# A change to a kernel

A Trainium2 kernel in Tile. Each change is traced through the code before it is run; then its result is given, and at the end why.

## The inputs

From the reference program:

~~~python
D_MODEL = 1024
BATCH = 1
SEQ = 1024
DEPTH = 1
MEM_LEN = 256
N_HEADS_MLA = 8
QK_NOPE_DIM = 64
QK_ROPE_DIM = 32
QK_HEAD_DIM = QK_NOPE_DIM + QK_ROPE_DIM
V_HEAD_DIM = 64
Q_LORA_RANK = 3 * D_MODEL // 8
KV_LORA_RANK = D_MODEL // 4
MLA_WIDTH = N_HEADS_MLA * V_HEAD_DIM
CONV_WIDTH = D_MODEL // 2
CONV_K = 3
N_HEADS_MEM = 4
MEM_HEAD_DIM = 128
MEM_WIDTH = N_HEADS_MEM * MEM_HEAD_DIM
N_BRANCH = 3
ROPE_BASE = 10000.0
Q_BLOCK = 128
EPS = 1e-6
IN_SIZES = (Q_LORA_RANK, KV_LORA_RANK, QK_ROPE_DIM,
            CONV_WIDTH, CONV_WIDTH, CONV_WIDTH,
            MEM_WIDTH,
            MLA_WIDTH, CONV_WIDTH, MEM_WIDTH,
            N_BRANCH * D_MODEL)
IN_WIDTH = sum(IN_SIZES)
kernel_name = 'hybrid_mla_shortconv_memxattn_encoder'
_drawn_inputs = setup_inputs
def setup_inputs(seed: int = 0) -> dict:
    key = jax.random.key(seed)
    ks = jax.random.split(key, 24)
    def nrm(k, shape, scale):
        return jax.random.normal(k, shape, jnp.float32) * scale
    def gain(k, shape):
        return 1.0 + 0.1 * jax.random.normal(k, shape, jnp.float32)
    x = nrm(ks[0], (BATCH, SEQ, D_MODEL), 1.0)
    mem = nrm(ks[1], (BATCH, MEM_LEN, D_MODEL), 1.0)
    offset = jax.random.randint(ks[2], (BATCH, 1), 0, 1024, dtype=jnp.int32)
    positions = jnp.arange(SEQ, dtype=jnp.int32)[None, :] + offset
    return {
        'x': x,
        'mem': mem,
        'positions': positions,
        'norm_g': gain(ks[3], (DEPTH, D_MODEL)),
        'w_in': nrm(ks[4], (DEPTH, D_MODEL, IN_WIDTH), D_MODEL ** -0.5),
        'b_gate': nrm(ks[5], (DEPTH, N_BRANCH * D_MODEL), 0.1),
        'q_norm_g': gain(ks[6], (DEPTH, Q_LORA_RANK)),
        'w_uq': nrm(ks[7], (DEPTH, Q_LORA_RANK, N_HEADS_MLA * QK_HEAD_DIM), Q_LORA_RANK ** -0.5),
        'kv_norm_g': gain(ks[8], (DEPTH, KV_LORA_RANK)),
        'w_ukv': nrm(ks[9], (DEPTH, KV_LORA_RANK, N_HEADS_MLA * (QK_NOPE_DIM + V_HEAD_DIM)), KV_LORA_RANK ** -0.5),
        'q_head_g': gain(ks[10], (DEPTH, QK_HEAD_DIM)),
        'k_head_g': gain(ks[11], (DEPTH, QK_HEAD_DIM)),
        'conv_w': nrm(ks[12], (DEPTH, CONV_K, CONV_WIDTH), CONV_K ** -0.5),
        'conv_b': nrm(ks[13], (DEPTH, CONV_WIDTH), 0.1),
        'mem_norm_g': gain(ks[14], (DEPTH, D_MODEL)),
        'w_mkv': nrm(ks[15], (DEPTH, D_MODEL, 2 * MEM_WIDTH), D_MODEL ** -0.5),
        'mem_q_g': gain(ks[16], (DEPTH, MEM_HEAD_DIM)),
        'mem_k_g': gain(ks[17], (DEPTH, MEM_HEAD_DIM)),
        'w_br_attn': nrm(ks[18], (DEPTH, MLA_WIDTH, D_MODEL), MLA_WIDTH ** -0.5),
        'w_br_conv': nrm(ks[19], (DEPTH, CONV_WIDTH, D_MODEL), CONV_WIDTH ** -0.5),
        'w_br_mem': nrm(ks[20], (DEPTH, MEM_WIDTH, D_MODEL), MEM_WIDTH ** -0.5),
        'w_out': nrm(ks[21], (DEPTH, D_MODEL, D_MODEL), D_MODEL ** -0.5),
    }
def setup_inputs(seed=0):
    import zlib
    import numpy as np
    out = dict(_drawn_inputs(seed))
    spreads = {}
    factors = {'b_gate': 4.716,
     'q_norm_g': 8.0,
     'kv_norm_g': 8.0,
     'q_head_g': 8.0,
     'k_head_g': 8.0,
     'mem_norm_g': 8.0,
     'mem_q_g': 8.0,
     'mem_k_g': 8.0,
     'conv_b': 6.672}
    for name, (base, spread) in spreads.items():
        noise = np.random.default_rng([zlib.crc32(name.encode()), seed]).standard_normal(out[name].shape)
        drawn = base * np.exp(spread * noise) if base else spread * noise
        out[name] = __import__('jax').numpy.asarray(drawn.astype(out[name].dtype))
    for name, factor in factors.items():
        out[name] = (out[name] * factor).astype(out[name].dtype)
    return out
~~~

## The kernel

This version passes the check below. Parts that the changes do not touch are left out, as marked.

~~~python
from contextlib import ExitStack
import numpy as np
import concourse.bass as bass
import concourse.tile as tile
from concourse import mybir
from concourse.masks import make_identity
F32 = mybir.dt.float32
F32R = mybir.dt.float32r
I32 = mybir.dt.int32
U16 = mybir.dt.uint16
AF = mybir.ActivationFunctionType
ALU = mybir.AluOpType
AX = mybir.AxisListType
PSUM = bass.MemoryType.PSUM
P = 128
S = 1024
D = 1024
TB = S // P
KT = D // P
M = 256
H = 8
DN, DR, DH, DV = 64, 32, 96, 64
QL, KL = 384, 256
HM, DM = 4, 128
EPS = 1e-6
MAGIC = 12582912.0
NB = 256
def _turn_parts():
    from fractions import Fraction
    two_pi = Fraction("6.28318530717958647692528676655900576839433879875021164194988918461563281257241799725606965068")
    rest = 1 / two_pi
    parts = []
    for i in range(5):
        unit = Fraction(1, 2 ** (14 + 12 * i))
        q = rest / unit
        n = q.numerator // q.denominator
        parts.append(float(n * unit))
        rest -= n * unit
    return parts
def step(gen, n=10 ** 9):
    for _, _ in zip(range(n), gen):
        pass
class K:
    def __init__(self, tc, a):
        self.tc = tc
        self.nc = tc.nc
        self.a = a
    def split(self, raw, hi, lo, eng="P", eng_lo=None):
        nc = self.nc
        eng_lo = eng_lo or eng
        if eng == "P":
            nc.gpsimd.tensor_scalar(out=hi, in0=raw, scalar1=1.0, scalar2=1.0, op0=ALU.mult, op1=ALU.mult)
        elif eng == "A":
            nc.scalar.copy(hi, raw)
        else:
            nc.vector.tensor_copy(hi, raw)
        e = nc.gpsimd if eng_lo == "P" else nc.vector
        e.tensor_tensor(out=lo, in0=raw, in1=hi.bitcast(F32), op=ALU.subtract)
    def evac(self, ps, hi, lo, scale=None):
        nc = self.nc
        if scale is None:
            nc.scalar.copy(hi, ps)
            nc.vector.tensor_tensor(out=lo, in0=ps, in1=hi.bitcast(F32), op=ALU.subtract)
        else:
            nc.scalar.activation(out=hi, in_=ps, func=AF.Copy, scale=scale)
            nc.vector.scalar_tensor_tensor(out=lo, in0=ps, scalar=scale, in1=hi.bitcast(F32), op0=ALU.mult, op1=ALU.subtract)
    def rstd(self, out, ssq, n):
        nc = self.nc
        k = ssq.shape[-1]
        nc.vector.tensor_scalar(out=out, in0=ssq, scalar1=1.0 / n, scalar2=EPS, op0=ALU.mult, op1=ALU.add)
        nc.gpsimd.tensor_tensor(out=out, in0=out, in1=self.nhalf[:, :k], op=ALU.pow)
    def mm3(self, out, lh, ll, rh, rl, f, e):
        mm = self.nc.tensor.matmul
        mm(out, lh, rh, start=f, stop=False)
        mm(out, lh, rl, start=False, stop=False)
        mm(out, ll, rh, start=False, stop=e)
    def pool(self, st, name, bufs=1, side="left", **k):
        return st.enter_context(self.tc.tile_pool(name=name, bufs=bufs, side=side, reuse_waits="tile", **k))
    def psum(self, st, name):
        return st.enter_context(self.tc.tile_pool(name=name, bufs=1, space=PSUM, reuse_waits="tile"))
    def run(self):
        tc, nc, a = self.tc, self.nc, self.a
        with ExitStack() as st:
            const = self.pool(st, "const")
            dram = st.enter_context(tc.tile_pool(name="dram", bufs=1, space=bass.MemoryType.DRAM))
            self.const = const
            self.ident = const.tile([P, P], F32, name="ident")
            make_identity(nc, self.ident)
            self.nhalf = const.tile([P, 8], F32, name="nhalf")
            nc.gpsimd.memset(self.nhalf, -0.5)
            nc.scalar.activation(out=const.tile([P, 8], F32, name="warm"), in_=self.nhalf, func=AF.Sin)
            sm = self.small = const.tile([P, 132], F32, name="small")
# ... lines 93 to 96 left out
            d["r"] = dram.tile([8, P, 3, S], F32, name="d_r")
            for n in ("ga", "gm"):
                d[n] = dram.tile([P, 4, S], F32, name="d_" + n)
            for n in ("oc", "om", "oa"):
                for x in "hl":
                    d[n + x] = dram.tile([P, 4, S], F32, name="d_%s%s" % (n, x))
            for n in "qk":
                d[n] = dram.tile([H, DH, 2, S], F32, name="d_" + n)
            d["v"] = dram.tile([P, TB, H, 2 * DV], F32, name="d_v")
            self.st = st
            self.s_o = st.enter_context(ExitStack())
            with ExitStack() as s2:
                sh = st.enter_context(ExitStack())
                hp = self.pool(sh, "hT")
                self.hh = hp.tile([P, KT, S], F32R, name="hh")
                self.hl = hp.tile([P, KT, S], F32R, name="hl")
# ... lines 113 to 115 left out
    def rope_tables(self, pool, pos, big, big2):
        nc, a, v = self.nc, self.a, self.nc.vector
        sh = [P, TB, 16]
        self.tabs = pool.tile([P, 2, 2, TB, 2, 16], F32, name="tabs")
        inv = self.small[:, 52:68]
        gr = self.small[:, 68:132].rearrange("p (i d) -> p i d", d=DR)
        gs = pool.tile([P, 2, DR], F32, name="gs")
        v.tensor_scalar_mul(gs[:, :, :16], gr[:, :, 16:], -1.0)
        v.tensor_copy(gs[:, :, 16:], gr[:, :, :16])
        posf = pool.tile([P, TB], F32, name="posf")
        v.tensor_copy(posf, pos)
        ang, t = (big2[:, i * 128:(i + 1) * 128].rearrange("p (t c) -> p t c", c=16) for i in range(2))
        hl, n2, f2 = (big[:, i * 256:(i + 1) * 256].rearrange("p (a t c) -> p a t c", a=2, c=16) for i in range(3))
        hi, lo = hl[:, 0], hl[:, 1]
        f, n = f2[:, 0], n2[:, 0]
        v.tensor_tensor(out=ang, in0=posf.unsqueeze(2).broadcast_to(sh), in1=inv.unsqueeze(1).broadcast_to(sh), op=ALU.mult)
# ... lines 132 to 140 left out
        flat = lambda x: x.rearrange("p a t c -> p (a t c)")
        h_, n_, f_ = flat(hl), flat(n2), flat(f2)
        for i, part in enumerate(reversed(_turn_parts())):
            v.tensor_scalar(out=n_, in0=h_, scalar1=part, scalar2=MAGIC, op0=ALU.mult, op1=ALU.add)
            yield
            v.tensor_scalar_add(n_, n_, -MAGIC)
            yield
            v.scalar_tensor_tensor(out=f_ if i == 0 else n_, in0=h_, scalar=part, in1=n_, op0=ALU.mult, op1=ALU.subtract)
            yield
            if i:
# ... lines 151 to 179 left out
    def phase1(self, sr):
        tc, nc, a, d = self.tc, self.nc, self.a, self.d
        v, gp = nc.vector, nc.gpsimd
        with ExitStack() as st:
            wp = self.pool(st, "wu")
            wk = self.pool(st, "wk0")
            sl = st.enter_context(ExitStack())
            wlp = self.pool(sl, "wlat", side="right")
            ps = self.psum(st, "ps0")
            gl = wp.tile([P, QL + KL], F32, name="gl")
            wh = wlp.tile([P, KT, 672], F32R, name="wh")
            wl = wlp.tile([P, KT, 672], F32R, name="wl")
            wkh = wp.tile([P, 2, 1024], F32R, name="wkh")
            wkl = wp.tile([P, 2, 1024], F32R, name="wkl")
            wqh = wp.tile([P, 3, 768], F32R, name="wuqh")
            wql = wp.tile([P, 3, 768], F32R, name="wuql")
            X, HN, LT, KN, QN = {}, {}, {}, {}, {}
            def load_x(tb):
                X[tb] = wk.tile([P, D], F32, name="raw", bufs=4)
                for hf in range(2):
                    c = slice(hf * 512, hf * 512 + 512)
                    nc.sync.dma_start(X[tb][:, c], a["x"][tb * P:(tb + 1) * P, c])
            def stA(tb):
                ts = slice(tb * P, (tb + 1) * P)
                x = X.pop(tb)
                st1 = wk.tile([P, 2], F32, name="st1", bufs=3)
                xs = x
                nc.scalar.activation(out=self.hl[:, :, ts], in_=x.rearrange("p (k c) -> p k c", c=P), func=AF.Square, accum_out=st1[:, 0:1])
                self.rstd(st1[:, 1:2], st1[:, 0:1], D)
                v.tensor_scalar_mul(xs, x, st1[:, 1:2])
                for g in range(2):
                    tr = ps.tile([P, 4, P], F32, name="tr", bufs=3)
                    for j in range(4):
                        kt = 4 * g + j
                        nc.tensor.transpose(tr[:, j, :], xs[:, kt * P:(kt + 1) * P], self.ident)
                        self.evac(tr[:, j, :], self.hh[:, kt, ts], self.hl[:, kt, ts], self.gc[:, kt:kt + 1])
            def stB(*tbs):
                acc = {}
                for i, tb in enumerate(tbs):
                    t = [ps.tile([P, 512], F32, name="mm", bufs=3) if i else ps.tile([P, 512], F32, name=n) for n in ("pq", "pk")]
                    acc[tb] = t[0][:, :QL], t[1][:, :KL + DR]
                for kt in range(KT):
                    for tb in tbs:
                        pq, pk = acc[tb]
                        ts = slice(tb * P, (tb + 1) * P)
                        h_, l_ = self.hh[:, kt, ts], self.hl[:, kt, ts]
                        f, e = kt == 0, kt == KT - 1
                        for lhs, w, s_, e_ in ((h_, wh, f, False), (h_, wl, False, False), (l_, wh, False, e)):
                            nc.tensor.matmul(pq, lhs, w[:, kt, :QL], start=s_, stop=e_)
                            nc.tensor.matmul(pk, lhs, w[:, kt, QL:], start=s_, stop=e_)
                for tb in tbs:
                    finB(tb, *acc[tb])
            def finB(tb, pq, pk):
                kro = wk.tile([P, 4, DR], F32, name="kro", bufs=5)
                kp = kro[:, 0, :]
                nc.scalar.copy(kp, pk[:, KL:])
                s = wk.tile([P, 5], F32, name="st2", bufs=5)
                ls = wk.tile([P, QL + KL], F32, name="ls", bufs=3)
# ... lines 238 to 244 left out
            def stC(tb):
                ls = HN[tb][0]
                hi = wk.tile([P, 5, P], F32R, name="lath")
                lo = wk.tile([P, 5, P], F32R, name="latl")
                for c0, n in ((0, 3), (3, 2)):
                    tr = ps.tile([P, 4, P], F32, name="tr", bufs=3)
                    for j in range(n):
                        nc.tensor.transpose(tr[:, j, :], ls[:, (c0 + j) * P:(c0 + j + 1) * P], self.ident)
                    self.evac(tr[:, :n, :], hi[:, c0:c0 + n, :], lo[:, c0:c0 + n, :])
                LT[tb] = (hi, lo)
            def stD(tb):
# ... lines 256 to 263 left out
                pv = ps.tile([P, 4, 2, DV], F32, name="mm", bufs=3)
                for k in range(2):
                    self.mm3(pv, hi[:, 3 + k, :], lo[:, 3 + k, :], wkh[:, k, 512:], wkl[:, k, 512:], k == 0, k == 1)
                vst = wd.tile([P, 4, 4, DV], F32R, name="vst")
                self.evac(pv, vst[:, :, 0:4:3, :], vst[:, :, 1:3, :])
                nc.sync.dma_start(d["v"][:, tb].rearrange("p h c -> p (h c)"), vst.rearrange("p a b c -> p (a b c)").bitcast(F32))
                pk = ps.tile([P, H, DN], F32, name="mm", bufs=3)
                for k in range(2):
                    self.mm3(pk, hi[:, 3 + k, :], lo[:, 3 + k, :], wkh[:, k, :512], wkl[:, k, :512], k == 0, k == 1)
                kn = KN[tb] = wd.tile([P, H, DH], F32, name="kn")
                sq = wd.tile([P, H, DN], F32, name="ksq")
                nc.scalar.activation(out=sq, in_=pk, func=AF.Square)
                s = wd.tile([P, 2 * H], F32, name="kst", bufs=2)
# ... lines 277 to 282 left out
                qn = QN[tb] = wd.tile([P, H, DH], F32, name="qn")
                s = wd.tile([P, 2 * H], F32, name="qst", bufs=2)
                pqs = []
                for g in range(2):
                    pq = ps.tile([P, 4, DH], F32, name="mm", bufs=3)
# ... lines 288 to 291 left out
                    sq = wd.tile([P, 4, DH], F32, name="qsq")
# ... lines 293 to 297 left out
                rb = wd.tile([P, H, DR], F32, name="rb")
# ... lines 299 to 304 left out
            def stE(tb):
                ts = slice(tb * P, (tb + 1) * P)
                for src, dst, i in ((KN.pop(tb), d["k"], 1), (QN.pop(tb), d["q"], 0)):
                    for g in range(2):
                        tr = ps.tile([P, 4, P], F32, name="tr", bufs=3)
                        for j in range(4):
                            nc.tensor.transpose(tr[:DH, j, :], src[:, 4 * g + j, :], self.ident)
                        t = wd.tile([DH, 4, 2, P], F32R, name="qkt", bufs=2)
                        self.evac(tr[:DH], t[:, :, 0, :], t[:, :, 1, :], self.hg[:, i:i + 1])
                        for x in range(2):
                            nc.sync.dma_start(dst[4 * g:4 * g + 4, :, x, ts].rearrange("h d s -> d h s"), t[:, :, x, :].bitcast(F32))
            s_stg = st.enter_context(ExitStack())
            stg = self.pool(s_stg, "stg")
            def load_w(src):
                n = src.shape[-1]
                raw = stg.tile([P, 672], F32, name="sw", bufs=9)
                nc.sync.dma_start(raw[:, :n], src)
                return raw[:, :n]
            warm = ps.tile([P, 4, P], F32, name="mm", bufs=3)
# ... lines 324 to 326 left out
            pos = wp.tile([P, TB], I32, name="pos")
# ... lines 328 to 333 left out
            rope = self.rope_tables(wp, pos, stg.tile([P, 768], F32, name="rope1"), stg.tile([P, 256], F32, name="rope2"))
            stA(0)
            stA(1)
            for kt in range(KT):
                self.split(raws[kt], wh[:, kt, :], wl[:, kt, :], *("AV" if kt in (1, 5) else "AP"))
            stB(0, 1)
            up = [(a["w_ukv"], wkh, wkl, k, c) for k in range(2) for c in (slice(512, 1024), slice(512))]
# ... lines 341 to 345 left out
            for t in range(2, TB):
# ... lines 347 to 351 left out
                if t == 2:
                    step(rope)
                    for i, (_, h_, l_, k, c) in enumerate(up):
                        self.split(raws[i], h_[:, k, c], l_[:, k, c], "A", "V" if i % 2 else "P")
                    s_stg.close()
                    wd = self.pool(st, "wk1")
# ... lines 358 to 362 left out
                if t == TB - 2:
                    self.items = self.gate_items("gm", 20) + self.gate_items("ga", 12)
                    self.items[0].update(eng="AP", dst=[wk.tile([P, D], F32R, name="raw", bufs=4) for x in "hl"], raw=wk.tile([P, D], F32, name="raw", bufs=4))
                    self.gen = self.dense(self.items)
                    next(self.gen)
                    self.pulled = 0
                    self.mm = lambda hf: ps.tile([P, 512], F32, name=("pq", "pk")[hf])
            sl.close()
            self.wp = self.pool(sr, "wst", side="right")
            self.ps = ps
            for t, n in zip(range(TB - 3, TB), (12, 36, 72)):
# ... lines 374 to 380 left out
    def dense(self, items):
        nc = self.nc
        raws, ws = {}, {}
        def load(i):
            if i < len(items) and i not in raws:
                raws[i] = items[i].get("raw") or self.wp.tile([P, 1024], F32, name="wraw", bufs=2)
                nc.sync.dma_start(raws[i], items[i]["src"])
        def split(i):
            if i < len(items):
                dst = items[i].get("dst")
                if dst is None:
                    dst = [self.wp.tile([P, 1024], F32R, name=n, bufs=2) for n in ("whi", "wlo")]
                load(i)
                self.split(raws[i], dst[0], dst[1], *items[i].get("eng", "P"))
                ws[i] = dst
# ... lines 396 to 407 left out
    def feat(self, fin):
        def body(wh, wl):
            mm = self.nc.tensor.matmul
            for hf in range(2):
                c = slice(hf * 512, hf * 512 + 512)
                o = self.mm(hf)
                for k in range(KT):
                    w1, w2 = wh[:, k * P:(k + 1) * P], wl[:, k * P:(k + 1) * P]
                    mm(o, w1, self.hh[:, k, c], start=k == 0, stop=False)
                    yield
                    mm(o, w1, self.hl[:, k, c], start=False, stop=False)
                    yield
                    mm(o, w2, self.hh[:, k, c], start=False, stop=k == KT - 1)
# ... lines 421 to 424 left out
    def pull(self, n=10 ** 9):
        for _ in range(n):
            try:
                next(self.gen)
            except StopIteration:
                return
            self.pulled += 1
    def pull_to(self, n):
        self.pull(n - self.pulled)
    def conv_items(self, wk):
        nc, a, d, v = self.nc, self.a, self.d, self.nc.vector
        items = []
        for c in range(4):
            T = {}
            def f_c(hf, cs, o, T=T):
                if hf == 0:
                    T["cc"] = wk.tile([P, S], F32, name="cc", bufs=1)
                    T["z"] = wk.tile([P, S + 2], F32, name="z", bufs=1)
                nc.scalar.copy(T["cc"][:, cs], o)
            def f_u(hf, cs, o, T=T, c=c):
                z, cw = T["z"], self.cw
                v.tensor_tensor(out=z[:, 1 + hf * 512:513 + hf * 512], in0=o, in1=T["cc"][:, cs], op=ALU.mult)
                if hf == 1:
                    nc.gpsimd.memset(z[:, 0:1], 0.0)
                    nc.gpsimd.memset(z[:, S + 1:S + 2], 0.0)
                    t = T["t"] = wk.tile([P, S], F32, name="t", bufs=1)
                    v.tensor_scalar(out=t, in0=z[:, 0:S], scalar1=cw[:, c, 0:1], scalar2=cw[:, c, 3:4], op0=ALU.mult, op1=ALU.add)
                    v.scalar_tensor_tensor(out=t, in0=z[:, 1:S + 1], scalar=cw[:, c, 1:2], in1=t, op0=ALU.mult, op1=ALU.add)
                    v.scalar_tensor_tensor(out=t, in0=z[:, 2:S + 2], scalar=cw[:, c, 2:3], in1=t, op0=ALU.mult, op1=ALU.add)
            def f_b(hf, cs, o, T=T):
                v.tensor_tensor(out=T["t"][:, cs], in0=o, in1=T["t"][:, cs], op=ALU.mult)
            def f_g(hf, cs, o, T=T, c=c):
                t = T["t"]
                if hf == 0:
                    T["sg"] = wk.tile([P, S], F32, name="csg", bufs=1)
                sg = T["sg"]
                nc.scalar.activation(out=sg[:, cs], in_=o, func=AF.Sigmoid)
                v.tensor_tensor(out=sg[:, cs], in0=o, in1=sg[:, cs], op=ALU.mult)
                v.tensor_tensor(out=t[:, cs], in0=t[:, cs], in1=sg[:, cs], op=ALU.mult)
                if hf == 1:
                    oh = wk.tile([P, S], F32R, name="coh", bufs=1)
                    ol = wk.tile([P, S], F32R, name="col", bufs=1)
                    self.split(t, oh, ol, "A", "V")
                    nc.sync.dma_start(d["och"][:, c], oh.bitcast(F32))
                    nc.sync.dma_start(d["ocl"][:, c], ol.bitcast(F32))
            for base, fin in ((4, f_c), (8, f_u), (0, f_b), (16, f_g)):
                items.append(dict(src=a["w_feat"][base + c], body=self.feat(fin)))
        return items
    def gate_items(self, name, base):
        nc, a, d, v = self.nc, self.a, self.d, self.nc.vector
        items = []
        for c in range(4):
            T = {}
            def fin(hf, cs, o, T=T, c=c):
                if hf == 0:
                    T["sg"] = self.wp.tile([P, S], F32, name="sg", bufs=3)
                sg = T["sg"]
                nc.scalar.activation(out=sg[:, cs], in_=o, func=AF.Sigmoid)
                v.tensor_tensor(out=sg[:, cs], in0=o, in1=sg[:, cs], op=ALU.mult)
                if hf == 1:
                    nc.sync.dma_start(d[name][:, c, :], sg)
            items.append(dict(src=a["w_feat"][base + c], body=self.feat(fin)))
        return items
    def r_items(self):
        nc, a, d = self.nc, self.a, self.d
        items = []
        for f in range(8):
            for b in range(3):
                T = {}
                def fin(hf, cs, o, T=T, f=f, b=b):
                    if hf == 0:
                        T["sg"] = self.wp.tile([P, S], F32, name="sg", bufs=3)
                    nc.scalar.activation(out=T["sg"][:, cs], in_=o, func=AF.Identity, bias=self.bg[:, b * 8 + f:b * 8 + f + 1])
                    if hf == 1:
                        nc.sync.dma_start(d["r"][f, :, b, :], T["sg"])
                items.append(dict(src=a["w_feat"][24 + b * 8 + f], body=self.feat(fin)))
        return items
    def phase2(self, st, sh):
        tc, nc, a, d = self.tc, self.nc, self.a, self.d
        v = nc.vector
        with ExitStack() as sm:
            mp = self.pool(sm, "mp", side="right")
            mt = M // P
            self.mk = [mp.tile([P, HM, M], F32R, name="mk" + x) for x in "hl"]
            self.mv = [mp.tile([P, mt, HM * DM], F32R, name="mv" + x) for x in "hl"]
            with ExitStack() as s2:
                self.ps = self.psum(s2, "ps1")
                self.nmm = 3
                self.mm = lambda hf: self.ps.tile([P, 512], F32, name="mm", bufs=self.nmm)
                with ExitStack() as s3:
                    wk = self.pool(s3, "wk1", side="right")
                    conv = self.conv_items(wk)
                    mkv = self.mkv_items(wk)
                    items = self.items
                    swq = self.st.enter_context(ExitStack())
                    wq = self.pool(swq, "wqm")
                    wq_t = [wq.tile([P, KT, 512], F32R, name="wq" + x) for x in "hl"]
                    for i, it in enumerate(conv):
                        if 3 < i <= 11:
                            it["eng"] = "AV"
                        items.append(it)
                        if 3 <= i < 11:
                            items.append(mkv[i - 3])
                        if i >= 12:
                            j = i - 12
                            dst = [t[:, 2 * j:2 * j + 2, :].rearrange("p a b -> p (a b)") for t in wq_t]
                            items.append(dict(src=a["w_qmem"][:, 2 * j:2 * j + 2, :].rearrange("p a b -> p (a b)"), dst=dst))
                    self.pull_to(240)
                    self.mem_norm(wk)
                    self.pull_to(1008)
                    self.mem_kv_a(wk)
                    self.pull_to(1056)
                    self.mem_kv_b(wk)
                    items += self.r_items()
                    items += self.br_items()
                    self.pull_to(1248)
            s_ps = st.enter_context(ExitStack())
            self.ps = self.psum(s_ps, "ps2")
            st.enter_context(tc.manual_schedule(engines={mybir.EngineType.PE}))
            self.mem_attn(sm, wq_t, swq)
            self.pull(-self.pulled % 24)
            s_ps.close()
        with ExitStack() as sm:
            self.ps = self.psum(st, "ps3")
            self.mla(sm, sh)
    def br_items(self):
        nc, a, d, v = self.nc, self.a, self.d, self.nc.vector
        br = [(1, "oc"), (2, "om"), (0, "oa")]
        order = [(g, b, n) for b, n in br for g in (0, 1)] + [(2, b, n) for b, n in br] + [(3, b, n) for b, n in br[1:] + br[:1]]
        todo = [(2 * g + x, b) for g, b, _ in order for x in range(2)]
        sigs, acc = {}, {}
        def ahead(n):
            while n > len(sigs) and todo:
                f, b = todo.pop(0)
                t = self.wp.tile([P, S], F32, name="sg", bufs=3)
                nc.sync.dma_start(t, d["r"][f, :, b, :])
                nc.scalar.activation(out=t, in_=t, func=AF.Sigmoid)
                sigs[f, b] = t
        self.ahead = ahead
        items = []
        for g, b, n in order:
            def body(wh, wl, g=g, b=b, n=n):
                mm = nc.tensor.matmul
                rh, rl = self.o[n]
                for x in range(2):
                    f = 2 * g + x
                    ahead(2)
                    sig = sigs.pop((f, b))
                    first, last = [[x[1] for x in order if x[0] == g][j] == b for j in (0, 2)]
                    if first:
                        acc[f] = (self.acc2 if f in (2, 3) else self.accp).tile([P, S], F32, name="acc", bufs=2)
                    for hf in range(2):
                        c = slice(hf * 512, hf * 512 + 512)
                        o = self.mm(hf)
                        for k in range(4):
                            w1, w2 = (w[:, x * 512 + k * P:x * 512 + (k + 1) * P] for w in (wh, wl))
                            mm(o, w1, rh[:, k, c], start=k == 0, stop=False)
                            yield
                            mm(o, w1, rl[:, k, c], start=False, stop=False)
                            yield
                            mm(o, w2, rh[:, k, c], start=False, stop=k == 3)
                            if k == 3:
                                if first:
                                    v.tensor_tensor(out=acc[f][:, c], in0=o, in1=sig[:, c], op=ALU.mult)
                                else:
                                    v.tensor_tensor(out=sig[:, c], in0=o, in1=sig[:, c], op=ALU.mult)
                                    v.tensor_tensor(out=acc[f][:, c], in0=acc[f][:, c], in1=sig[:, c], op=ALU.add)
                                if last:
                                    self.split(acc[f][:, c], self.y[f][0][:, c], self.y[f][1][:, c], "A", "V")
                            yield
            items.append(dict(src=a["w_br"][g, b], body=body))
        return items
    def mem_norm(self, wk):
        nc, a, v = self.nc, self.a, self.nc.vector
        gb = wk.tile([P, D], F32, name="mgb")
        nc.sync.dma_start(gb, a["mem_norm_g"].partition_broadcast(P))
        for t_ in range(M // P):
            ts = slice(t_ * P, (t_ + 1) * P)
            x = wk.tile([P, D], F32, name="mx")
            nc.sync.dma_start(x, a["mem"][ts, :])
            xs = wk.tile([P, D], F32, name="mxs")
            s1 = wk.tile([P, 2], F32, name="ms1", bufs=2)
# ... lines 607 to 610 left out
            for g in range(2):
                tr = self.ps.tile([P, 4, P], F32, name="tr1", bufs=1)
# ... lines 613 to 617 left out
    def mkv_items(self, wk):
        nc, a = self.nc, self.a
        self.mh = wk.tile([P, KT, M], F32R, name="mh")
        self.ml = wk.tile([P, KT, M], F32R, name="ml")
        self.pm = [self.ps.tile([P, 2, 512], F32, name="pm", bufs=2) for _ in range(M // P)]
        items = []
        for kt in range(KT):
            def body(wh, wl, kt=kt):
                f, e = kt == 0, kt == KT - 1
                for t_ in range(M // P):
                    ts = slice(t_ * P, (t_ + 1) * P)
                    for lhs, w, s_, e_ in ((self.mh, wh, f, False), (self.mh, wl, False, False), (self.ml, wh, False, e)):
                        for hf in range(2):
                            nc.tensor.matmul(self.pm[t_][:, hf, :], lhs[:, kt, ts], w[:, hf * 512:hf * 512 + 512], start=s_, stop=e_)
                            yield
            items.append(dict(src=a["w_mkv"][:, kt, :], body=body))
        return items
    def mem_kv_a(self, wk):
        self.mkn = []
        for t_ in range(M // P):
            self.evac(self.pm[t_][:, 1, :], self.mv[0][:, t_, :], self.mv[1][:, t_, :])
            kn = wk.tile([P, HM, DM], F32, name="mkn", bufs=2)
            self.head_norm(wk, kn, self.pm[t_][:, 0, :].rearrange("p (h d) -> p h d", d=DM), HM, DM)
            self.mkn.append(kn)
    def mem_kv_b(self, wk):
        nc = self.nc
        for t_ in range(M // P):
            ts = slice(t_ * P, (t_ + 1) * P)
            tr = self.ps.tile([P, 4, P], F32, name="tr1", bufs=1)
            for h in range(HM):
                nc.tensor.transpose(tr[:, h, :], self.mkn[t_][:, h, :], self.ident)
            self.evac(tr, self.mk[0][:, :, ts], self.mk[1][:, :, ts], self.mg[:, 1:2])
            self.pull(12)
    def head_norm(self, wk, out, ps, nh, dh):
        nc = self.nc
        sq = wk.tile([P, nh, dh], F32, name="hsq")
        nc.scalar.activation(out=sq, in_=ps, func=AF.Square)
        s = wk.tile([P, 2 * nh], F32, name="hst", bufs=3)
        nc.vector.tensor_reduce(out=s[:, :nh], in_=sq, axis=AX.X, op=ALU.add)
        self.rstd(s[:, nh:], s[:, :nh], dh)
        nc.vector.tensor_tensor(out=out, in0=ps, in1=s[:, nh:].unsqueeze(2).broadcast_to([P, nh, dh]), op=ALU.mult)
    def mem_attn(self, st, wq, swq):
# ... lines 660 to 663 left out
        wk = self.pool(st, "wk3", bufs=2, side="right")
        QN, QT, PR, PT = {}, {}, {}, {}
        def q(tb):
            ts = slice(tb * P, (tb + 1) * P)
            pq = ps.tile([P, 512], F32, name="mm", bufs=3)
            for kt in range(KT):
                self.mm3(pq, self.hh[:, kt, ts], self.hl[:, kt, ts], wq[0][:, kt, :], wq[1][:, kt, :], kt == 0, kt == KT - 1)
            QN[tb] = wk.tile([P, HM, DM], F32, name="qn")
            self.head_norm(wk, QN[tb], pq.rearrange("p (h d) -> p h d", d=DM), HM, DM)
        def qt(tb):
            tr = ps.tile([P, 4, P], F32, name="tr", bufs=2)
            for h in range(HM):
                nc.tensor.transpose(tr[:, h, :], QN[tb][:, h, :], self.ident)
            del QN[tb]
            QT[tb] = (wk.tile([P, HM, P], F32R, name="qh"), wk.tile([P, HM, P], F32R, name="ql"))
            self.evac(tr, *QT[tb], self.mg[:, 0:1])
        def sm(tb):
            qh, ql = QT.pop(tb)
            s = ps.tile([P, HM, M], F32, name="s")
            for h in range(HM):
                self.mm3(s[:, h, :], qh[:, h, :], ql[:, h, :], self.mk[0][:, h, :], self.mk[1][:, h, :], True, True)
            mx = wk.tile([P, 4 * HM], F32, name="mx4", bufs=3)
            v.tensor_reduce(out=mx[:, 0:HM], in_=s, axis=AX.X, op=ALU.max)
            v.tensor_scalar_mul(mx[:, HM:2 * HM], mx[:, 0:HM], -sc)
            p = PR[tb] = wk.tile([P, HM, M], F32, name="p")
            for h in range(HM):
                nc.scalar.activation(out=p[:, h, :], in_=s[:, h, :], func=AF.Exp, scale=sc, bias=mx[:, HM + h:HM + h + 1], accum_out=mx[:, 2 * HM + h:2 * HM + h + 1])
            v.reciprocal(mx[:, 3 * HM:], mx[:, 2 * HM:3 * HM])
            nc.gpsimd.tensor_tensor(out=p, in0=p, in1=mx[:, 3 * HM:].unsqueeze(2).broadcast_to([P, HM, M]), op=ALU.mult)
        def t(tb):
            blk, j = divmod(tb, NB // P)
            js = slice(j * P, (j + 1) * P)
            p = PR.pop(tb)
            if j == 0:
                PT[blk] = [[wk.tile([P, 2, mt, NB], F32R, name="pt" + x) for x in "hl"] for _ in range(2)]
            for g in range(2):
                tr = ps.tile([P, 2, mt, P], F32, name="tr", bufs=2)
                for h in range(2):
                    for k in range(mt):
                        nc.tensor.transpose(tr[:, h, k, :], p[:, 2 * g + h, k * P:(k + 1) * P], self.ident)
                self.evac(tr, PT[blk][g][0][:, :, :, js], PT[blk][g][1][:, :, :, js])
        def o(blk):
            bs = slice(blk * NB, (blk + 1) * NB)
            pts = PT.pop(blk)
            for g in range(2):
                gs = slice(2 * g, 2 * g + 2)
                gm = wk.tile([P, 2, NB], F32, name="gm", bufs=1)
                nc.sync.dma_start(gm, d["gm"][:, gs, bs])
                ob = wk.tile([P, 2, NB], F32, name="om", bufs=1)
                po = ps.tile([P, 2, NB], F32, name="po")
# ... lines 714 to 719 left out
                oh = wk.tile([P, 2, NB], F32R, name="omh", bufs=1)
                ol = wk.tile([P, 2, NB], F32R, name="oml", bufs=1)
# ... lines 722 to 725 left out
        for i in range(TB + 2):
# ... lines 727 to 731 left out
            if 0 <= i - 1 < TB:
                qt(i - 1)
                self.pull(10)
                sm(i - 1)
            else:
                self.pull(10)
            if i >= 2:
                t(i - 2)
                self.pull(10)
                if i % 2:
                    o((i - 3) // 2)
                else:
                    self.pull(10)
    def open_heads(self):
        self.HD = {}
        self.s_kvq = self.st.enter_context(ExitStack())
        self.kvq = self.pool(self.s_kvq, "kvq", bufs=2)
        self.QB = {}
        self.load_q(0)
        self.load_head(0)
        self.load_q(1)
    def load_head(self, h):
        if h >= H:
            return
        nc, d, kp = self.nc, self.d, self.kvq
        k = kp.tile([DH, 2, S], F32R, name="k")
        vv = kp.tile([P, TB, 2 * DV], F32R, name="v")
        nc.sync.dma_start(k.bitcast(F32), d["k"][h])
        nc.sync.dma_start(vv.bitcast(F32), d["v"][:, :, h, :])
        self.HD[h] = (k, vv)
    def load_q(self, u):
        h, c = divmod(u, S // NB)
        if h < H:
            q = self.QB[u] = self.kvq.tile([DH, 2, NB], F32R, name="q", bufs=3)
            self.nc.sync.dma_start(q.bitcast(F32), self.d["q"][h][:, :, c * NB:(c + 1) * NB])
    def mla(self, st, sh):
        tc, nc, a, d = self.tc, self.nc, self.a, self.d
        v, ps = nc.vector, self.ps
        sc = DH ** -0.5
        nj = NB // P
        NBLK = S // NB
        self.o = {}
        wk_s = st.enter_context(ExitStack())
        wk = self.pool(wk_s, "wk5", side="right")
        HD, load = self.HD, self.load_head
        PL, PT, cur = {}, {}, {}
        halves = lambda x: x.bitcast(U16).rearrange("p (c h) -> p h c", h=2)
        def sm(i):
            h, tb = divmod(i, TB)
            k = HD[h][0]
            if i % nj == 0:
                self.load_q(i // nj + 2)
            q = self.QB[i // nj]
            ts = slice(i % nj * P, (i % nj + 1) * P)
            s = ps.tile([P, S], F32, name="s", bufs=2)
            for qi, ki, s_, e_ in ((0, 0, True, False), (0, 1, False, False), (1, 0, False, True)):
                for hf in range(2):
                    c = slice(hf * 512, hf * 512 + 512)
                    nc.tensor.matmul(s[:, c], q[:, qi, ts], k[:, ki, c], start=s_, stop=e_)
            mx = wk.tile([P, 4], F32, name="mx", bufs=4)
            v.reduce_max(out=mx[:, 0:1], in_=s, axis=AX.X)
            v.tensor_scalar_mul(mx[:, 1:2], mx[:, 0:1], -sc)
            p = wk.tile([P, S], F32, name="p", bufs=2)
            nc.scalar.activation(out=p, in_=s, func=AF.Exp, scale=sc, bias=mx[:, 1:2], accum_out=mx[:, 2:3])
            v.reciprocal(mx[:, 3:4], mx[:, 2:3])
            nc.gpsimd.tensor_scalar(out=p, in0=p, scalar1=mx[:, 3:4], scalar2=1.0, op0=ALU.mult, op1=ALU.mult)
            pl = wk.tile([P, 2, S], U16, name="pl", bufs=2)
            PL[i] = wk.tile([P, 2, TB, P], U16, name="plt", bufs=2)
            for x in range(2):
                v.tensor_copy(pl[:, x], halves(p)[:, x])
                nc.sync.dma_start_transpose(PL[i][:, x], pl[:, x])
        def t(i):
            u, j = divmod(i, nj)
            js = slice(j * P, (j + 1) * P)
            if j == 0:
                PT[u] = [wk.tile([P, TB, NB], F32R, name="pt" + x, bufs=2) for x in "hl"]
            pl = PL.pop(i).rearrange("p h a b -> p h (a b)")
            p = wk.tile([P, TB, P], F32, name="pw", bufs=1)
            pw = halves(p.rearrange("p a b -> p (a b)"))
            nc.scalar.copy(pw[:, 0], pl[:, 0])
            nc.scalar.copy(pw[:, 1], pl[:, 1])
            self.split(p, PT[u][0][:, :, js], PT[u][1][:, :, js], "P", "V")
        def pv(u):
            h, blk = divmod(u, NBLK)
            bs = slice(blk * NB, (blk + 1) * NB)
            vv = HD[h][1]
            pth, ptl = PT.pop(u)
            po = ps.tile([P, NB], F32, name="po")
            for kb in range(TB):
                nc.tensor.matmul(po, vv[:, kb, :], pth[:, kb, :], start=kb == 0, stop=False)
            for kb in range(TB):
                nc.tensor.matmul(po, vv[:, kb, :], ptl[:, kb, :], start=False, stop=kb == TB - 1)
            pr, od = divmod(h, 2)
            if od == 0 and blk == 0:
                cur["o"] = wk.tile([P, S], F32, name="o", bufs=1)
            o = cur["o"]
            a0, b0 = (0, 64) if od == 0 else (64, 0)
            tmp = wk.tile([P, NB], F32, name="otmp")
            nc.scalar.copy(tmp[a0:a0 + 64, :], po[b0:b0 + 64, :])
            v.tensor_tensor(out=o[a0:a0 + 64, bs], in0=po[a0:a0 + 64, :], in1=tmp[a0:a0 + 64, :], op=ALU.add)
            if od == 1:
                gp = nc.gpsimd
                oh = wk.tile([P, NB], F32R, name="oah")
                ol = wk.tile([P, NB], F32R, name="oal")
                ga = wk.tile([P, NB], F32, name="ga")
                nc.sync.dma_start(ga, d["ga"][:, pr, bs])
                gp.tensor_tensor(out=o[:, bs], in0=o[:, bs], in1=ga, op=ALU.mult)
                self.split(o[:, bs], oh, ol)
                nc.sync.dma_start(d["oah"][:, pr, bs], oh.bitcast(F32))
                nc.sync.dma_start(d["oal"][:, pr, bs], ol.bitcast(F32))
        N = H * TB
        r_end = 1248 + 24 * 48
        rest = 72
        for i in range(N + 5):
            if i % TB == TB - 4 and 0 < i // TB < H:
                load(i // TB + 1)
            n = (r_end - rest - self.pulled) // (N + 5 - i)
            if i < N:
                sm(i)
                self.pull(n // 2)
            if i == 0:
                load(1)
            if i >= 5 and (i - 5) % 2 == 0:
                pv((i - 5) // 2)
            if 0 <= i - 2 < N:
                t(i - 2)
            self.pull(n - n // 2 if i < N else n)
        wk_s.close()
        self.alloc_o(self.pool(self.st, "oc", side="right"), "oc")
        self.load_o("oc")
        self.ahead(2)
        self.pull_to(r_end)
        self.s_kvq.close()
        sh.close()
        self.open_out()
    def alloc_o(self, pool, n):
        self.o[n] = [pool.tile([P, 4, S], F32R, name=n + x) for x in "hl"]
    def load_o(self, n):
        for k in range(4):
            for t, x in zip(self.o[n], "hl"):
                self.nc.sync.dma_start(t[:, k, :].bitcast(F32), self.d[n + x][:, k, :])
    def open_out(self):
        self.accp = self.pool(self.st, "acc")
        self.alloc_o(self.pool(self.s_o, "om"), "om")
        self.load_o("om")
    def phase3(self, st):
        tc, nc, a, d = self.tc, self.nc, self.a, self.d
        v = nc.vector
        wp = self.wp
        with ExitStack() as s2:
            yp = self.pool(st, "y", side="right")
            self.y = [[yp.tile([P, S], F32R, name="y%d%s" % (f, x)) for x in "hl"] for f in range(6)]
            self.alloc_o(self.pool(self.s_o, "oa"), "oa")
            self.load_o("oa")
            s3 = ExitStack()
            self.acc2 = self.pool(s3, "acc2", side="right")
            ps = self.ps = self.psum(st, "ps6")
            self.nmm = 8
            self.pull_to(1248 + 24 * 48 + 6 * 48)
            s3.close()
            yp = self.pool(st, "yb", side="right")
            self.y += [[yp.tile([P, S], F32R, name="y%d%s" % (f, x)) for x in "hl"] for f in (6, 7)]
            self.pull()
        self.s_o.close()
        wo_p = self.pool(st, "wo")
        wo = []
        for f in range(8):
            raw = wp.tile([P, S], F32, name="wraw", bufs=2)
            nc.sync.dma_start(raw, a["w_out"][:, f, :])
            hi, lo = (wo_p.tile([P, D], F32R, name="wo%d%s" % (f, x)) for x in "hl")
            self.split(raw, hi, lo, *("AV" if f % 2 else "PP"))
            wo.append((hi, lo))
        def load_xr(tb):
            x = self.accp.tile([P, D], F32, name="acc", bufs=2) if tb % 4 < 2 else wp.tile([P, D], F32, name="sg", bufs=3)
            nc.sync.dma_start(x, a["x"][tb * P:(tb + 1) * P, :])
            return x
        def fin(tb, c, po, x):
            v.tensor_tensor(out=x[:, c], in0=po, in1=x[:, c], op=ALU.add)
            nc.sync.dma_start(a["out"][tb * P:(tb + 1) * P, c], x[:, c])
        def mm(po, f, tb, c):
            ts = slice(tb * P, (tb + 1) * P)
            self.mm3(po, self.y[f][0][:, ts], self.y[f][1][:, ts], wo[f][0][:, c], wo[f][1][:, c], f == 0, f == 7)
        half = [slice(0, 512), slice(512, 1024)]
        xs = [load_xr(tb) for tb in range(4)]
        po = [[ps.tile([P, 512], F32, name="mm", bufs=8) for _ in half] for _ in range(4)]
        for f in range(8):
            for tb in range(4):
                for c, o in zip(half, po[tb]):
                    mm(o, f, tb, c)
                    if f == 7:
                        fin(tb, c, o, xs[tb])
        for tb in range(4, TB):
            x = load_xr(tb)
            n = 512 if tb < TB - 1 else 256
            for c0 in range(0, D, n):
                c = slice(c0, c0 + n)
                o = ps.tile([P, 512], F32, name="mm", bufs=8)[:, :n]
                for f in range(8):
                    mm(o, f, tb, c)
                fin(tb, c, o, x)
_SHAPES = {
    "x": (S, D), "mem": (M, D), "positions": (P, TB), "small": (P, 132),
    "w_lat": (P, KT, 672), "lat_g": (QL + KL,), "w_feat": (48, P, 1024),
    "mem_norm_g": (D,), "w_mkv": (P, KT, 1024),
    "w_qmem": (P, KT, 512), "w_ukv": (P, 2, 1024), "w_uq": (P, 3, 768),
    "w_br": (4, 3, P, 1024), "w_out": (P, 8, 1024),
}
def layout(i):
    i = {k: np.asarray(v)[0] for k, v in i.items()}
    w = i["w_in"].reshape(KT, P, -1)
    rows = lambda m: np.ascontiguousarray(m.transpose(1, 0, 2))
    o = {k: i[k] for k in ("x", "mem", "mem_norm_g")}
    o["lat_g"] = np.concatenate([i["q_norm_g"], i["kv_norm_g"]])
    o["positions"] = i["positions"].reshape(TB, P).T
    inv = np.float32(10000.0) ** (-np.arange(0, DR, 2, dtype=np.float32) / np.float32(DR))
    head = np.ones((P, 2), np.float32)
    head[:DN, 0], head[:DN, 1] = i["q_head_g"][:DN], i["k_head_g"][:DN]
    row = lambda v: np.broadcast_to(v, (P, v.size))
    o["small"] = np.concatenate([
        i["norm_g"].reshape(KT, P).T, i["b_gate"].reshape(24, P).T,
        np.concatenate([i["conv_w"], i["conv_b"][None]], 0).reshape(4, 4, P).transpose(2, 1, 0).reshape(P, 16),
# ... lines 953 to 965 left out
def kernel(**inputs):
# ... lines 967 to 970 left out
    for name, arr in layout(inputs).items():
        assert arr.shape == _SHAPES[name]
        arrays["in_" + name] = arr
        aps[name] = nc.dram_tensor("in_" + name, arr.shape, mybir.dt.from_np(arr.dtype), kind="ExternalInput").ap()
    out = nc.dram_tensor("out_0_dram", (1, S, D), F32, kind="ExternalOutput").ap()
# ... lines 976 to 981 left out
~~~

## The check

Each version is built for the chip and then run in the instruction-level simulator with its race detector on. The run must end, and the outputs must be finite and agree with the reference within bounds. A version can fail by a data race, a semaphore race, a deadlock, NaN or inf, wrong values, a read of memory that it has not written, or a refusal by the build. The simulator fills memory that was never written with NaN and refuses most reads of bytes that still belong to an earlier tile. Tile gives a tile its slot at its first write; tiles of one tag take their slots in the order in which the code first writes them, while other ready work may be reordered; a deadlock over slots is found when the kernel is built. The race detector takes semaphore waits and drains, with what follows from them, as order. Queue order serves between TensorE's matmuls and transposes, except in the row-tile case below; on another engine it does not order a compute instruction's write after an earlier compute instruction's read, whatever the distance. It also counts as data races, when nothing orders them, two engines on one PSUM bank and 32-partition quadrant, reads included; two matmuls from different row tiles of one tiling mode into one bank and quadrant; and two Pool instructions in which different Q7 cores both read or both write the same 16 partitions, the cores being counted from each operand's start partition. A wait on an engine's compute instruction covers its earlier compute instructions. Most reads of SBUF or PSUM bytes last written under another tensor's name are refused, padding included.

## Change 1, to the kernel above

~~~diff
--- before.py
+++ after.py
@@ -477,7 +477,7 @@
             T = {}
             def fin(hf, cs, o, T=T, c=c):
                 if hf == 0:
-                    T["sg"] = self.wp.tile([P, S], F32, name="sg", bufs=3)
+                    T["sg"] = self.wp.tile([P, S], F32, name="sg", bufs=2)
                 sg = T["sg"]
                 nc.scalar.activation(out=sg[:, cs], in_=o, func=AF.Sigmoid)
                 v.tensor_tensor(out=sg[:, cs], in0=o, in1=sg[:, cs], op=ALU.mult)
@@ -493,7 +493,7 @@
                 T = {}
                 def fin(hf, cs, o, T=T, f=f, b=b):
                     if hf == 0:
-                        T["sg"] = self.wp.tile([P, S], F32, name="sg", bufs=3)
+                        T["sg"] = self.wp.tile([P, S], F32, name="sg", bufs=2)
                     nc.scalar.activation(out=T["sg"][:, cs], in_=o, func=AF.Identity, bias=self.bg[:, b * 8 + f:b * 8 + f + 1])
                     if hf == 1:
                         nc.sync.dma_start(d["r"][f, :, b, :], T["sg"])
@@ -556,7 +556,7 @@
         def ahead(n):
             while n > len(sigs) and todo:
                 f, b = todo.pop(0)
-                t = self.wp.tile([P, S], F32, name="sg", bufs=3)
+                t = self.wp.tile([P, S], F32, name="sg", bufs=2)
                 nc.sync.dma_start(t, d["r"][f, :, b, :])
                 nc.scalar.activation(out=t, in_=t, func=AF.Sigmoid)
                 sigs[f, b] = t
@@ -796,7 +796,7 @@
             v.reciprocal(mx[:, 3:4], mx[:, 2:3])
             nc.gpsimd.tensor_scalar(out=p, in0=p, scalar1=mx[:, 3:4], scalar2=1.0, op0=ALU.mult, op1=ALU.mult)
             pl = wk.tile([P, 2, S], U16, name="pl", bufs=2)
-            PL[i] = wk.tile([P, 2, TB, P], U16, name="plt", bufs=2)
+            PL[i] = wk.tile([P, 2, TB, P], U16, name="plt", bufs=3)
             for x in range(2):
                 v.tensor_copy(pl[:, x], halves(p)[:, x])
                 nc.sync.dma_start_transpose(PL[i][:, x], pl[:, x])
@@ -842,17 +842,17 @@
         N = H * TB
         r_end = 1248 + 24 * 48
         rest = 72
-        for i in range(N + 5):
+        for i in range(N + 6):
             if i % TB == TB - 4 and 0 < i // TB < H:
                 load(i // TB + 1)
-            n = (r_end - rest - self.pulled) // (N + 5 - i)
+            n = (r_end - rest - self.pulled) // (N + 6 - i)
             if i < N:
                 sm(i)
                 self.pull(n // 2)
             if i == 0:
                 load(1)
-            if i >= 5 and (i - 5) % 2 == 0:
-                pv((i - 5) // 2)
+            if i >= 6 and (i - 6) % 2 == 0:
+                pv((i - 6) // 2)
             if 0 <= i - 2 < N:
                 t(i - 2)
             self.pull(n - n // 2 if i < N else n)
@@ -902,7 +902,7 @@
             self.split(raw, hi, lo, *("AV" if f % 2 else "PP"))
             wo.append((hi, lo))
         def load_xr(tb):
-            x = self.accp.tile([P, D], F32, name="acc", bufs=2) if tb % 4 < 2 else wp.tile([P, D], F32, name="sg", bufs=3)
+            x = self.accp.tile([P, D], F32, name="acc", bufs=2) if tb % 4 < 2 else wp.tile([P, D], F32, name="sg", bufs=2)
             nc.sync.dma_start(x, a["x"][tb * P:(tb + 1) * P, :])
             return x
         def fin(tb, c, po, x):
~~~

### Trace

1. The hunks, in order.
   - `gate_items`, `r_items` and `ahead`: tag "sg" of pool "wst", `[P, S]` F32, 4096 B a slot, goes from 3 slots to 2.
   - `sm` in `mla`: tag "plt" of "wk5", `[P, 2, TB, P]` U16, 2·8·128·2 = 4096 B, goes from 2 slots to 3.
   - The loop of `mla`: 69 trips become 70, the divisor of `n` follows, and `pv(u)` moves from trip 5+2u to trip 6+2u.
   - `load_xr`: the same tag "sg", 2 slots.

2. Space. While "wk5" is open, "wst" shrinks by 4096 B and "wk5" grows by 4096 B, both on the right side, so the sum is unchanged. Elsewhere "wst" is only smaller. No operand changes shape, dtype or engine.

3. The `plt` tag. `PL[i]` is written by two `dma_start_transpose` calls in trip i and read by the two `nc.scalar.copy` calls of `t(i)` in trip i+2. A third slot only loosens the wait. Both transposes stay on the one sync queue, so there is no second transposing stream.

4. Loop bounds. N = 64. `pv(0)` runs in trip 6, `pv(16)` in trip 38, `pv(31)` in trip 68, and trip 69 runs none. That is 32 calls, as before. In the last trip the divisor is 70 − 69 = 1, so `pulled` ends at `r_end - rest`, as the passing code ends it.

5. Does the later `pv` run out of "pt" slots? `PT[u]` has 2 slots per name and is first written by `t(2u)` in trip 2u+2. In trip 6 the text has `pv((i - 6) // 2)` first, then `t(4)` makes `PT[2]`. `PT[0]` has had its last read traced by then. Mid-run, trip 38: `pv(16)`, then `t(36)` makes `PT[18]` while only `PT[17]` is live. Two suffice. `pv(0)` needs `t(0)` and `t(1)`, traced in trips 2 and 3.

6. Does the later `pv` meet the head loads? `load(i // TB + 1)` runs at trip 8h+4 and makes head h+1's "k" and "v", each with 2 slots. The last `pv` of head h−1 is u = 4h−1, now in trip 8h+4 rather than 8h+3, and below the load in the text. So the new "v" DMA is traced before the last read of the tile whose slot it needs.
   With h = 1: the load of head 2 in trip 12 waits for `pv(3)` in trip 12. `pv(3)` reads `HD[0][1]` and `PT[3]`, whose `t(6)` and `t(7)` were in trips 8 and 9, with their transposes in trips 6 and 7. Nothing there comes from the waiting DMA. `sm(12)`, ahead of it on PE, uses head 1's k and q tile 6, loaded in trip 8. There is no cycle, and the slot's release orders the DMA after the matmuls. `HD` keeps head 0's handle under its own key, so the read is of the right tile. Head 2's v is first read by `pv(8)` in trip 22. "k" of head 0 had its last read in `sm(7)`.

7. `o`, `otmp`, `oah` and `oal` change only in trip. All `d["oah"]` stores are traced before `load_o("oa")` in `phase3`.

8. The tag "sg" in steady use. A gate or r item holds one tile until its store, so two slots alternate. In `br_items`, `ahead(2)` leaves the current tile and the next; the one popped before has all its readers traced. That is two live.

9. The tag "sg" at the hand-over is the hard place. An r item has 2·8·3 = 48 yields, so `rest = 72` stops halfway through item 22. The lines at the end of `feat.body` are left out; `br_items` does its evacuation before the yield, and if `feat` does likewise, item 22's half 0 has been written. Then `self.ahead(2)` makes two tiles, and `pull_to(r_end)` finishes item 22 and runs item 23. First-write order is: item 22 (slot A), ahead1, ahead2, item 23.
   - ahead1 takes slot B after item 21's store.
   - ahead2 waits for item 22's half 1 and its store. Those do not need ahead2; the store may pass the waiting load, as other ready work may be reordered. In DRAM ahead2 reads r[1, :, 1] and item 22 stores r[7, :, 1]: disjoint.
   - item 23's first `activation` waits for ahead1's release, that is for the two `v.tensor_tensor` of the first branch body, x = 0, traced later in `phase3`.
   With three slots item 23 took item 22's slot and had no such wait.

10. Does that long wait close into a cycle? The readers of ahead1 need 24 branch matmuls in two PSUM tiles, and `acc[0]`.
    - PE comes to them after item 23's matmuls. Those need "mm" tiles of "ps3", 3 slots: item 22's half 1 is evacuated into slot A, so item 23's two tiles fit and PE goes on.
    - `acc` reuses space on the left side freed by `sh.close()` and `s_kvq.close()`. It waits for readers of `hh` or of the attention tiles; item 23's matmuls have run, and its activations read PSUM, not `hh`.
    - `self.o["oc"]` is loaded into the space of "wk5", finished by then.
    - The branch weights use "whi" and "wlo", freed by matmuls and not by evacuations.
    - PSUM: "ps6" has eight one-bank slots over all eight banks, and item 23 still holds two banks. "ps3" holds "s" (2 slots of 2 banks), "mm" (3) and "po" (1). "s" is asked for first, in `sm(0)`, before `self.pull`. If slots are laid out in that order, banks 0–3 are "s" and the first two "ps6" tiles land there. `reuse_waits="tile"` indicates waits per overlapping tile. Then x = 0 runs, ahead1 is released, item 23 evacuates, and the chain is finite. If the first two tiles had to wait for item 23's banks, it would be a deadlock; the printed lines do not fix the placement.

11. After that, ahead3 for (2, 1) is traced at x = 1 and follows item 23 on the tag. x = 1 uses ahead2, which does not depend on ahead3. No cycle.

12. `load_xr`: `xs` takes two "acc" and two "sg" tiles (tb = 2, 3), all live through f = 7. Two slots hold them exactly, all `sigs` having been popped. tb = 6 and 7 reuse them after `fin` and its store.

13. Weighing. Values are unchanged, no unwritten bytes are read, and slot releases order every reuse. The riskiest new access is item 23's first write to "sg", which waits for a branch reader traced in `phase3`; `ps = self.ps = self.psum(st, "ps6")` with eight slots lets that reader go ahead, provided it need not wait for item 23's banks. Next comes the head load of step 6, which waits for a `pv` that does not need it. A pass is forecast, with a slot deadlock as the main alternative.

Verdict before the run: it passes the check (chance of passing: 60 in 100).

### Result

The version deadlocked.

~~~text
DeadlockException: Deadlock detected!
Tile sg_8625 (needed by I-8626, InstActivation from kernel.py::497) is waiting for a slot of tag 'sg' (without tag= or offset=, a tile's tag is its name) of pool 'wst' (bufs=2); all of that tag's slots are held by sg_8561, sg_8564.
Tile whi_8775 (needed by I-8777, InstTensorScalarPtr from kernel.py::52) is waiting for a slot of tag 'whi' (without tag= or offset=, a tile's tag is its name) of pool 'wst' (bufs=2); all of that tag's slots are held by whi_8594, whi_8708.
Tile wraw_8849 (needed by I-8850, InstDMACopy from kernel.py::387) is waiting for a slot of tag 'wraw' (without tag= or offset=, a tile's tag is its name) of pool 'wst' (bufs=2); all of that tag's slots are held by wraw_8712, wraw_8779.
If the tiles on a line above must be live at the same time, raise bufs= for their tag or give some of them another tag.
  line 977, in kernel: with tile.TileContext(nc, schedule_with_timeline_sim=True) as tc:
~~~

## Trying a fix

Steps 9 and 10 found it: `sg_8625`, first written by the `AF.Identity` activation at kernel.py::497, is item 23's tile. With bufs=2, the holders `sg_8561` and `sg_8564` are the two tiles of `self.ahead(2)`. The "whi" and "wraw" lines are the stalled branch weights behind them.

~~~diff
--- before.py
+++ after.py
@@ -860,5 +860,5 @@
         self.alloc_o(self.pool(self.st, "oc", side="right"), "oc")
         self.load_o("oc")
-        self.ahead(2)
+        self.ahead(1)
         self.pull_to(r_end)
         self.s_kvq.close()
~~~

Only one prefetched tile now precedes item 23, so item 23 takes item 22's slot after its store. The first branch body's own `ahead(2)` makes the second tile, which waits only for item 23's store. Neither wait needs a branch matmul. Space, values and the third "plt" slot are unchanged. The remaining risk is a later fault hidden by this one, in `phase3` or in the later `pv`. Chance of passing: 88 in 100.

The patched version passed the check.

The run confirms that with one `ahead` tile before `self.pull_to(r_end)` the build orders every instruction and the check passes; the patched version was not run on a chip. The patch cures the fault. It gives up one prefetch: the second tile's load and `AF.Sigmoid` are now traced in the first branch body. The third "plt" slot, the later `pv` and two "sg" slots stay. The message does not say what kept the branch reads of the first `ahead` tile from being ordered; that the link runs through PSUM is inferred and remains unproven.

## Why change 1 failed

By the check's description, a tile takes its slot at its first write, and tiles of one tag do so in code order. The slot stays held until the tile's last accessor. So a tile traced before the last producer, but read only after it, must leave that producer a slot it can get. Before the change, the third "sg" slot did this: the last r item could take the one that item 22's store frees.

On a chip. The build stops while the instructions are being ordered, so no program exists and nothing reaches a chip.

The trace in hindsight. Step 10 went wrong. Step 9 had the exact wait, "item 23's first `activation` waits for ahead1's release", but step 10 called the chain finite after "If slots are laid out in that order". That rested on bank placement and on a reading of `reuse_waits="tile"`, which nothing printed fixes. Step 13 then weighed an open condition as a pass.

The printed code gave reason to put more weight on a deadlock, though it does not prove one. `self.ahead(2)` stood before `self.pull_to(r_end)`, and `rest = 72` leaves, at 48 yields an item, half of item 22 and all of item 23. The readers of the `ahead` tiles are in `br_items`, behind new "ps6" tiles with slots over all eight banks, while item 23 holds two. An earlier-traced instruction waited for a later one across a PSUM pool change.

Step 8's "That is two live" speaks of `br_items` and is true there; the patched version passes with two slots. Recounted, the `plt` bytes, the trip numbers of `pv` and the head loads stand.

To carry over. When a tag shared by producer items and prefetched tiles loses a slot, count the live tiles at the hand-over: prefetched ones plus the producer still to come. If an earlier-traced write must then wait for a later-traced reader, look for anything that the reader needs from that write, such as space or a PSUM bank that it frees. Where the printed lines do not show the reader free of it, weigh a slot deadlock heavily.
